# A change to a kernel

A Trainium2 kernel in raw Bass. Each change is traced through the code before it is run; then its result is given, and at the end why.

## The inputs

From the reference program:

~~~python
D_MODEL = 1024
BATCH = 1
SEQ = 512
DEPTH = 1
GRID_W = 64
CTX_LEN = 256
RET_HEADS = 4
RET_DK = 128
RET_DV = 128
RET_CHUNK = 128
GLA_HEADS = 4
GLA_DK = 64
GLA_DV = 128
GLA_RANK = 16
GLA_TAU = 16.0
GLA_CHUNK = 64
RET_WIDTH = RET_HEADS * RET_DV
GLA_WIDTH = GLA_HEADS * GLA_DV
D_MIX = RET_WIDTH + GLA_WIDTH
D_FF = 2816
N_MOD = 9
ROPE_BASE = 10000.0
EPS = 1e-6
IN_WIDTHS = (RET_HEADS * RET_DK, RET_HEADS * RET_DK, RET_WIDTH, RET_WIDTH,
             GLA_HEADS * GLA_DK, GLA_HEADS * GLA_DK, GLA_WIDTH, GLA_WIDTH, GLA_RANK, GLA_RANK)
IN_COLS = sum(IN_WIDTHS)
IN_SPLITS = tuple(int(v) for v in np.cumsum(IN_WIDTHS)[:-1])
N_ATTN_HEADS = 8
HEAD_DIM = 64
ATTN_WIDTH = N_ATTN_HEADS * HEAD_DIM
N_RG_BLOCKS = 8
RG_WIDTH = 512
RG_BLOCK = RG_WIDTH // N_RG_BLOCKS
MIX_WIDTH = ATTN_WIDTH + RG_WIDTH
IN_COLS_2 = 3 * ATTN_WIDTH + 2 * RG_WIDTH
DILATED_PATTERNS = ((128, 1), (512, 4), (2048, 16))
BAND_BLOCK = 64
ROPE_THETA = 10000.0
CONV_WIDTH = 4
RG_C = 8.0
def setup_inputs(seed=0):
    out = dict(first_inputs(seed))
    for name, value in second_inputs(seed + 1).items():
        if name != "x":
            out[name + "_2"] = value
    return out
def setup_inputs(seed=0):
    import zlib
    import numpy as np
    out = dict(_drawn_inputs(seed))
    spreads = {}
    factors = {'norm1_w': 5.843,
     'ret_norm_w': 6.61,
     'gla_norm_w': 6.976,
     'norm3_w': 6.271,
     'rg_a_b_2': 8.0,
     'rg_x_b_2': 8.0,
     'norm_cross_g_2': 8.0,
     'norm_mem_g_2': 6.988,
     'norm_mlp_g_2': 5.491}
    for name, (base, spread) in spreads.items():
        noise = np.random.default_rng([zlib.crc32(name.encode()), seed]).standard_normal(out[name].shape)
        drawn = base * np.exp(spread * noise) if base else spread * noise
        out[name] = jnp.asarray(drawn.astype(out[name].dtype))
    for name, factor in factors.items():
        out[name] = (out[name] * factor).astype(out[name].dtype)
    return out
~~~

## The kernel

This version passes the check below. Parts that the changes do not touch are left out, as marked.

~~~python
import math
from contextlib import ExitStack
import numpy as np
import concourse.bass as bass
from concourse import mybir
P = 128
D = 1024
KC = D // P
LAT, CTX = 512, 256
TOK = LAT + CTX
HALF = TOK // 2
DFF = 2816
FF = DFF // P
FF_GROUPS = (8, 8, 6)
assert sum(FF_GROUPS) == FF
DFF2 = 4096
NMOD = 9
# ... lines 18 to 20 left out
ADA_RING = 3
ADA_PE = 16
ADA_COLS = ADA_PE * P
# ... lines 24 to 42 stand in the diff
P_FFN1 = 0
P_WIN = P_FFN1 + N_FFN1
L1_OUTS = len(L1_SIZES) * KC
# ... lines 46 to 54 left out
VEC_WIDTHS = dict(norm1_w=8, norm2_w=8, norm3_w=8, final_norm_w=8, norm_mix_g_2=8, norm_cross_g_2=8, norm_mem_g_2=8,
                  norm_mlp_g_2=8, norm_final_g_2=8, ada_b=72, ret_norm_w=4, gla_norm_w=4, gla_gate_b_f=2,
                  gla_gate_b_b=2, conv_b_2=4, conv_w_2=16, rg_a_b_2=8, rg_x_b_2=8, rg_lambda_2=8)
VEC_AT, _n = {}, 0
for _k, _w in VEC_WIDTHS.items():
    VEC_AT[_k] = _n
    _n += _w
N_VEC = _n
# ... lines 63 to 92 left out
def build(nc, x_t, ctx_t, cond, ada_t, vecs, panels, lr_w, gate_w, decays, rope_grid, u_tab, level_masks, diag2, ident_h,
# ... lines 94 to 97 left out
    with ExitStack() as stack:
# ... lines 99 to 102 left out
        R_RAW, R_HI, R_LO, R_XL, R_XC, R_H, R_G = 0, 16 * KB, 32 * KB, 48 * KB, 64 * KB, 72 * KB, 120 * KB
        R_TMP, R_ADA, R_VEC = 168 * KB, 180 * KB, 202 * KB
# ... lines 105 to 114 left out
        g1_hi = at("g1_hi", 4 * TOK, R_G, f32r)
        g1_lo = at("g1_lo", 4 * TOK, R_G + 12 * KB, f32r)
        h32 = [at(f"h32_{kc}", TOK, R_G + (18 + 6 * (kc % 4) + 3 * (kc // 4)) * KB) for kc in range(KC)]
        t_hi = [at(f"t_hi{j}", 3 * HALF, R_G + 24 * KB + j * 4608, f32r) for j in range(4)]
        t_lo_at = [R_G + 42 * KB] + [R_MORE + j * 4608 for j in range(3)]
        t_lo = [at(f"t_lo{j}", 3 * HALF, t_lo_at[j], f32r) for j in range(4)]
        t32 = [at(f"t32_{j}", 3 * HALF, t_lo_at[j]) for j in range(4)]
# ... lines 122 to 126 left out
        prod = at("prod", 2 * TOK, R_TMP + 6 * KB)
# ... lines 128 to 135 left out
        mods = at("mods", 2 * NMOD * KC, R_VEC + 800)
        scales = at("scales", 5 * KC, R_VEC + 1408)
        gates = at("gates", 4 * KC, R_VEC + 1664)
# ... lines 139 to 237 left out
        ada_used = sem("ada_used")
# ... lines 239 to 243 left out
        act_chain, dve_chain = sem("act_chain"), sem("dve_chain")
        mods_ready = sem("mods_ready")
        silu_done, up_evac, ghi_done, g_ready, down_evac = (sem(n) for n in ("silu_done", "up_evac", "ghi_done", "g_ready", "down_evac"))
# ... lines 247 to 274 left out
        h32_done, t_sums, t_rounded, t_ready, t4_rounded, t4_ready = (
            sem(n) for n in ("h32_done", "t_sums", "t_rounded", "t_ready", "t4_rounded", "t4_ready"))
# ... lines 277 to 304 left out
        def vcol(name, j=0, n=1):
            return vec[:, VEC_AT[name] + j:VEC_AT[name] + j + n]
        def mod(row, part):
            c = (row * NMOD + part) * KC
            return mods[:, c:c + KC]
        class Norm:
            def __init__(self, n, T, A, B, last=False):
                self.n, self.T, self.A, self.B, self.last = n, T, A, B, last
                self.xn0 = {4: 3, 7: 4}.get(n, n) * KC
# ... lines 314 to 322 left out
        def md(row, part):
            return lambda kc: mods[:, (row * NMOD + part) * KC + kc:(row * NMOD + part) * KC + kc + 1]
        def vc(name):
            return lambda kc: vcol(name, kc)
        norms = [Norm(0, TOK, (sc(0), sc(1)), (md(0, 0), md(1, 0))),
                 Norm(1, TOK, (sc(2), sc(3)), (md(0, 3), md(1, 3))),
                 Norm(2, LAT, (sc(4),), (md(0, 6),)),
                 Norm(3, LAT, (vc("final_norm_w"),), None, True),
                 Norm(4, LAT, (sc(0),), None),
                 Norm(5, LAT, (vc("norm_cross_g_2"),), None),
                 Norm(6, LAT, (vc("norm_mlp_g_2"),), None),
                 Norm(7, LAT, (vc("norm_final_g_2"),), None, True)]
        H_BEFORE = [sum(8 for m in norms[:n] if not m.last) for n in range(9)]
        def hidden_groups():
            f, rows = 0, []
            f = FF
            for layer, (p0, T, sizes, gated) in ((1, (P_FFN2, LAT, FF_GROUPS, True)), (2, (P_MLP, LAT, (8,) * 4, False))):
                p, o = p0, L1_OUTS + (KC, 6 * KC)[layer - 1]
                for n, g in enumerate(sizes):
# ... lines 342 to 348 left out
        squares = [prod[:, 0:TOK], act_a[:, TOK:2 * TOK]]
        def ada_rows(k):
            return 2 * min(k, ADA_BOTH) + max(k - ADA_BOTH, 0)
# ... lines 352 to 362 stand in the diff
            return 4 * (m % 2) + 1
        def bank_y(m):
            return 4 * (m % 2) + 2
        def bank_z(m):
            return 4 * (m % 2) + 3
        def raw_block(m, row, half):
            c = (pair_panel(m) + row) % RING * PANEL + half * 512
# ... lines 370 to 381 left out
        def outputs_of(A):
            return (o_hi, o_lo) if A is SELF else (co_hi, co_lo)
        def attention_items(heads, q, k, v, dk, keys, n0, p0, s0):
            return dict(heads=heads, q=q, k=k, v=v, dk=dk, keys=keys, n0=n0, h0=p0, s0=s0, n=heads * LT)
# ... lines 386 to 391 left out
        def prob_cols(A, hd):
            if A is SELF:
# ... lines 394 to 397 left out
        def item(A, n):
            if A is SELF:
# ... lines 400 to 406 left out
        WIN_BANK = {n: 2 * (first % RING) for n, (_, first, _) in enumerate(WIN)}
# ... lines 408 to 417 left out
        def _(sp):
# ... lines 419 to 435 left out
            def ada_load(k):
                j = (k - ADA_PE) % ADA_RING
                if k >= ADA_PE + ADA_RING:
                    sp.wait_ge(ada_used, ada_rows(k - ADA_RING + 1))
                sp.dma_start(ada_w[:, j * D:(j + 1) * D], ada_t[k]).then_inc(ada_ready[j], 16)
            def first_panel(p):
                s = p % RING
# ... lines 443 to 452 stand in the diff
                    ada_load(k)
                late = [k for k in ADA_OF[st] if k - ADA_RING in ADA_OF[st]]
                for k in ADA_OF[st]:
                    if k not in late:
                        ada_load(k)
# ... lines 458 to 467 left out
        def _(pool):
# ... lines 469 to 494 left out
            def low_operand(m, j):
                if j < 6:
                    pool.wait_ge(s_hi, 6 * m + j + 1)
                else:
                    pool.wait_ge(hi_done, pair_panel(m) + 2)
# ... lines 500 to 505 left out
            low_part(1, 1)
            pool.wait_ge(h_ready, KC)
# ... lines 508 to 514 stand in the diff
                    low_part(d, L1_DOWN[n] + d)
            with pool.Fori(P_WIN // RING, P_WOUT // RING) as i:
                for s in range(RING):
# ... lines 518 to 527 left out
        def _(act):
            chain = [0]
            def link(ins):
                chain[0] += 1
                ins.then_inc(act_chain, 1)
                act.wait_ge(act_chain, chain[0])
            def round_panel(s, turn, p_done=None):
                act.wait_ge(raw_ready[s], turn * 16)
                if p_done is not None:
# ... lines 537 to 539 left out
            def round_ahead(p0, i, c):
                q = p0 + c + 2
                round_panel(q % RING, i + (q // RING + 1), i * RING + (q - RING))
            def square(m, kc):
                if m.n == 0:
                    act.wait_ge(x_loaded, 32)
                else:
                    act.wait_ge(down_evac, x_final(m.n) + kc + 1)
# ... lines 548 to 553 left out
            def scaled_hi(m, kc):
                act.wait_ge(down_evac, x_final(m.n) + kc + 1)
# ... lines 556 to 560 left out
            def square_both(kc):
# ... lines 562 to 564 left out
                plain, scaled = (act_a[:, 0:LAT], prod[:, TOK:TOK + LAT]) if kc == 0 else (a[:, 0:LAT] for a in squares)
                act.activation(plain, x, ACT.Square).then_inc(sq_ready, 1)
                act.activation(scaled, x, ACT.Square, scale=vcol("final_norm_w", kc)).then_inc(sq_ready, 1)
# ... lines 568 to 573 left out
            def memory_hi():
                for kc in range(KC):
                    act.activation(h_hi[:, KC * LAT + kc * CTX:KC * LAT + (kc + 1) * CTX], x_ctx[:, kc * CTX:(kc + 1) * CTX], ACT.Copy,
                                   scale=vcol("norm_mem_g_2", kc)).then_inc(mem_hi, 1)
# ... lines 578 to 583 left out
            def norm(m):
# ... lines 585 to 594 left out
                for kc in range(KC):
                    act.wait_ge(xn_ready, m.xn0 + kc + 1)
                    b = (kc % 2) * TOK
                    for j, (_, n, c0, _) in enumerate(m.segs()):
                        o = h_hi[:, m.at(kc, c0):m.at(kc, c0) + n]
                        if m.B is None:
                            ins = act.activation(o, prod[:, b + c0:b + c0 + n], ACT.Copy)
                        else:
                            ins = act.activation(o, prod[:, b + c0:b + c0 + n], ACT.Identity, bias=m.B[j](kc))
                    ins.then_inc(hhi_done, 1)
                    if m.n == 0:
                        for j, (_, n, c0, _) in enumerate(m.segs()):
                            ins = act.activation(h32[kc][:, c0:c0 + n], prod[:, b + c0:b + c0 + n], ACT.Identity, bias=m.B[j](kc))
# ... lines 608 to 610 left out
            def hidden_up(G):
# ... lines 612 to 614 left out
                def hidden(i, early=False):
                    for u in range(f_per):
# ... lines 617 to 622 left out
                        if not G["gated"]:
                            act.wait_ge(up_evac, f + 3)
                            act.activation(prod[:, b:b + T], act_a[:, b:b + T], ACT.Square)
                            act.activation(g_hi[:, ds(fo, T)], act_a[:, b:b + T], ACT.Square).then_inc(ghi_done, 1)
                            continue
                        act.wait_ge(panel_done, done(G["p_up"] + i * RING + u * per_f))
                        act.wait_ge(up_evac, f + 1)
# ... lines 630 to 632 left out
                        act.wait_ge(up_evac, f + 3)
                        act.activation(g_hi[:, ds(fo, T)], prod[:, b:b + T], ACT.Copy).then_inc(ghi_done, 1)
# ... lines 635 to 639 left out
            def first_rounded(f):
                act.wait_ge(panel_done, done(2 * f))
                act.wait_ge(up_evac, f + 2)
                act.activation(columns_of(act_a, 0, TOK), outputs(4 * (f % 2), TOK), ACT.Silu).then_inc(silu_done, 1)
# ... lines 644 to 662 stand in the diff
                else:
                    act.wait_ge(panel_done, done(p - 1))
                ins = act.activation(half_slot(whi, j), operand(m, j), ACT.Copy)
                if j < 6:
                    ins.then_inc(s_hi, 1)
                else:
                    ins.then_inc(hi_done, 2)
            def round_next(m, j):
                if not last_pair(m):
                    round_operand(m + 1, j)
                    return
                d = {1: 0, 3: 1, 5: 2, 6: 3}.get(j)
                if d is not None:
                    q = L1_DOWN[pair_group(m)] + d
                    round_panel(q % RING, q // RING + 1)
            def pair_products(m):
# ... lines 679 to 695 left out
                round_next(m, 4)
                act.wait_ge(prod_done, 6 * m + 6)
                round_next(m, 5)
# ... lines 699 to 705 stand in the diff
                act.activation(g1_hi[:, c + HALF:c + TOK], v, ACT.Copy).then_inc(ghi_done, 1)
            def first_layer():
                for f in range(L1_SIZES[0]):
                    first_rounded(f)
                act.wait_ge(panel_done, done(L1_DOWN[0] - 1))
                for e in range(2):
                    act.activation(late_halves(h_hi, e), t4[e][:, :].rearrange("p (k n) -> p k n", k=2), ACT.Copy).then_inc(t4_rounded, 1)
# ... lines 713 to 723 stand in the diff
                for o in range(2, KC):
                    square(norms[1], o)
            def hidden_down(G):
# ... lines 727 to 732 left out
            def outputs_and_squares(p0, m):
# ... lines 734 to 737 left out
                for o in range(KC):
                    q = p0 + o + 2
# ... lines 740 to 763 left out
            def gate_step(n):
# ... lines 765 to 769 left out
                elif 2 <= n < 6:
# ... lines 771 to 774 left out
                    for b in range(2):
                        ins = act.activation(gate_y[:, b * HALF:(b + 1) * HALF], bank(1 + 4 * hp + 2 * b, HALF), ACT.Identity,
                                             bias=vcol(("gla_gate_b_f", "gla_gate_b_b")[d], hp))
# ... lines 778 to 781 left out
            def round_for(p0, p1, first, n_p):
                for q in range(p0 + first + (2 if first == 0 else 3), min(p0 + first + n_p + 3, p1 + 2)):
# ... lines 784 to 1034 left out
            def merged(A, c):
                act.wait_ge(a_values, 2 * c + 2 if A is SELF else A["h0"] + c + 1)
# ... lines 1037 to 1126 left out
        def _(dve):
            chain = [0]
            def link(ins):
                chain[0] += 1
                ins.then_inc(dve_chain, 1)
                dve.wait_ge(dve_chain, chain[0])
            def ada_products(k, w, rows, rows_done):
                for r in range(rows):
                    dve.wait_ge(ada_used, rows_done + r)
                    dve.scalar_tensor_tensor(out=ada_prod[:, :], in0=w, scalar=1.0, in1=cond_b[:, r * D:(r + 1) * D], op0=ALU.mult,
                                             op1=ALU.mult, accum_out=mods[:, r * NMOD * KC + k:r * NMOD * KC + k + 1]).then_inc(ada_used, 1)
            def ada_chunk(k):
                s = (k - ADA_PE) % ADA_RING
                dve.wait_ge(ada_ready[s], ((k - ADA_PE) // ADA_RING + 1) * 16)
                ada_products(k, ada_w[:, s * D:(s + 1) * D], 2 if k < ADA_BOTH else 1, ada_rows(k))
            def add_bias(parts, rows):
                n = (parts[1] - parts[0]) * KC
                for r in range(rows):
                    c = (r * NMOD + parts[0]) * KC
                    link(dve.tensor_tensor(mods[:, c:c + n], mods[:, c:c + n], vcol("ada_b", parts[0] * KC, n), ALU.add))
            def norm_scale(j, row, part, w):
                link(dve.scalar_tensor_tensor(scales[:, j * KC:(j + 1) * KC], mod(row, part), 1.0, vcol(w, 0, KC), ALU.add, ALU.mult))
            def add_squares(m, kc):
                if kc == KC - 1 and m.apart:
                    dve.sem_inc(sum_done, 1)
                    return
                dve.wait_ge(sq_ready, m.n * KC + kc + 1)
                if kc >= 2:
                    dve.wait_ge(sum_done, m.n * (KC - 1) + kc - 1)
                dve.tensor_tensor(act_a[:, 0:m.T], act_a[:, 0:m.T], squares[kc % 2][:, 0:m.T], ALU.add).then_inc(sum_done, 1)
            def add_both(kc):
# ... lines 1158 to 1161 left out
                dve.tensor_tensor(prod[:, TOK:TOK + LAT], prod[:, TOK:TOK + LAT], squares[1][:, 0:LAT], ALU.add).then_inc(sum_done, 1)
# ... lines 1163 to 1184 left out
            def norm(m):
# ... lines 1186 to 1188 left out
                for kc in range(KC + 1):
                    if kc < KC:
# ... lines 1191 to 1193 left out
                        for j, (xs, n, c0, _) in enumerate(m.segs()):
                            o = xs[:, kc * n:(kc + 1) * n] if m.last else prod[:, b + c0:b + c0 + n]
# ... lines 1196 to 1198 left out
                    if kc > 0 and not m.last:
# ... lines 1200 to 1203 left out
                        for j, (_, n, c0, _) in enumerate(m.segs()):
                            sl = slice(m.at(k, c0), m.at(k, c0) + n)
                            src = prod[:, b + c0:b + c0 + n]
                            if m.B is None:
# ... lines 1208 to 1213 left out
            def mix_weights():
                dve.tensor_tensor(scales[:, 0:KC], vcol("final_norm_w", 0, KC), vcol("norm_mix_g_2", 0, KC), ALU.mult)
# ... lines 1216 to 1219 left out
            def memory_lo():
                for kc in range(KC):
                    dve.wait_ge(mem_hi, kc + 1)
                    sl, src = slice(KC * LAT + kc * CTX, KC * LAT + (kc + 1) * CTX), x_ctx[:, kc * CTX:(kc + 1) * CTX]
                    ins = dve.scalar_tensor_tensor(h_lo[:, sl], src, vcol("norm_mem_g_2", kc), h_hi[:, sl].bitcast(f32), ALU.mult, ALU.subtract)
# ... lines 1225 to 1228 left out
            def final_rows():
                dve.wait_ge(rstd_ready, 5)
                for kc in range(KC):
                    x = x_lat[:, kc * LAT:(kc + 1) * LAT]
                    dve.scalar_tensor_tensor(x, x, vcol("final_norm_w", kc), bank(3), ALU.mult, ALU.mult).then_inc(xn_ready, 1)
            def hidden_up(G):
# ... lines 1235 to 1237 left out
                with dve.Fori(0, G["g"] // f_per) as i:
                    for u in range(f_per):
# ... lines 1240 to 1245 left out
                        if G["gated"]:
                            dve.tensor_tensor(columns_of(prod, b, T), columns_of(act_a, b, T), outputs(4 * u + 2, T), ALU.mult).then_inc(up_evac, 1)
                        else:
                            dve.scalar_tensor_tensor(act_a[:, b:b + T], outputs(2 * u, T), 0.0, r_rows[:, :], ALU.max, ALU.mult)\
                                .then_inc(up_evac, 1)
                        dve.wait_ge(ghi_done, f + 1)
                        fo = (i * f_per + u) * TOK
                        dve.tensor_tensor(g_lo[:, ds(fo, T)], prod[:, b:b + T], g_hi[:, ds(fo, T)].bitcast(f32), ALU.subtract)\
# ... lines 1254 to 1262 stand in the diff
                    link(dve.tensor_tensor(d1, b1[:, HALF:TOK], b1[:, 0:HALF], ALU.subtract))
                    dve.tensor_tensor(d3, b2[:, HALF:TOK], b1[:, HALF:TOK], ALU.subtract)
                    link(dve.tensor_tensor(d2, b2[:, HALF:TOK], d1, ALU.subtract))
                    dve.tensor_tensor(d4, b2[:, 0:HALF], d2, ALU.subtract).then_inc(t_sums, 1)
            def token_low(j):
                dve.wait_ge(t_rounded, j + 1)
                dve.tensor_tensor(t_lo[j][:, :], t32[j][:, :], t_hi[j][:, :].bitcast(f32), ALU.subtract).then_inc(t_ready, 1)
            def first_output(f):
                dve.wait_ge(panel_done, done(2 * f + 1))
                dve.wait_ge(silu_done, f + 1)
                dve.tensor_tensor(columns_of(prod, 0, TOK), columns_of(act_a, 0, TOK), outputs(4 * (f % 2) + 2, TOK), ALU.mult).then_inc(up_evac, 1)
                dve.wait_ge(ghi_done, f + 1)
                sl = slice(f * TOK, (f + 1) * TOK)
                dve.tensor_tensor(g1_lo[:, sl], prod[:, 0:TOK], g1_hi[:, sl].bitcast(f32), ALU.subtract).then_inc(g_ready, 1)
            def weight_sums(m, part):
                a11, a12, a21, a22 = (raw_block(m, r, c) for r, c in ((0, 0), (0, 1), (1, 0), (1, 1)))
                if part == 0:
                    p = pair_panel(m)
# ... lines 1281 to 1286 left out
                elif part == 1:
                    dve.wait_ge(s_lo, 6 * m + 1)
                    dve.wait_ge(s_made, 4 * m + 2)
                    dve.tensor_tensor(a11, a21, a11, ALU.subtract).then_inc(s_made, 1)
                else:
                    dve.wait_ge(s_lo, 6 * m + 4)
# ... lines 1293 to 1299 stand in the diff
                dve.tensor_tensor(v, v, up_b[:, HALF:TOK], ALU.mult).then_inc(up_evac, 1)
                dve.wait_ge(g1_rounded, m + 1)
                dve.tensor_tensor(g1_lo[:, c:c + HALF], x, g1_hi[:, c:c + HALF].bitcast(f32), ALU.subtract)
                dve.wait_ge(ghi_done, f + 1)
                dve.tensor_tensor(g1_lo[:, c + HALF:c + TOK], v, g1_hi[:, c + HALF:c + TOK].bitcast(f32), ALU.subtract).then_inc(g_ready, 1)
# ... lines 1305 to 1315 left out
            def first_down(n, o):
                c, q = o % RING, L1_DOWN[n] + o // 2
                if o % 2 == 0:
                    dve.wait_ge(out_half, 4 * n + o // 2 + 1)
                else:
                    dve.wait_ge(panel_done, done(q))
                dve.wait_ge(down_evac, n * KC + o + 1)
# ... lines 1323 to 1330 stand in the diff
                for d in range(4):
                    if ada[d] is not None:
                        ada_chunk(ada[d])
                    if d == 1 and nxt is not None:
                        weight_sums(nxt, 1)
                    if d == 3 and nxt is not None:
# ... lines 1337 to 1370 stand in the diff
                        .then_inc(t4_ready, 1)
# ... lines 1372 to 1380 stand in the diff
                        for k in ada[:1]:
                            ada_chunk(k)
                        if not last_pair(m):
                            weight_sums(m + 1, 1)
# ... lines 1385 to 1391 stand in the diff
                def output(o, c):
                    dve.wait_ge(panel_done, done(G["p_down"] + o))
                    dve.wait_ge(down_evac, G["o0"] + o + 1)
                    if G["gated"]:
                        ins = add(x_lat[:, ds(o * LAT, LAT)], bank(2 * c), gates[:, ds(o + 3 * KC, 1)])
# ... lines 1397 to 1399 left out
                    ins.then_inc(down_evac, 1)
# ... lines 1401 to 1404 left out
                if G["last"]:
                    for o in range(KC):
# ... lines 1407 to 1409 left out
                        elif o:
                            add_squares(norms[(3, 7)[G["layer"] - 1]], o)
# ... lines 1412 to 1433 left out
            def residual(p0, o0, gate, m):
                for o in range(KC):
                    dve.wait_ge(panel_done, done(p0 + o))
                    dve.wait_ge(down_evac, o0 + o + 1)
                    dst = x_lat[:, o * LAT:(o + 1) * LAT]
                    if gate is None:
                        ins = dve.tensor_tensor(dst, bank(2 * (o % RING)), dst, ALU.add)
                    else:
                        ins = dve.scalar_tensor_tensor(dst, bank(2 * (o % RING)), gates[:, gate * KC + o:gate * KC + o + 1], dst, ALU.mult, ALU.add)
                    ins.then_inc(down_evac, 1)
                    if m.late:
                        dve.wait_ge(down_evac, x_final(m.n) + o + 1)
                        scaled_lo(m, o)
                    if o:
                        add_squares(m, o)
            def head_norm_step(j, t):
# ... lines 1450 to 1453 left out
                elif t == 3:
# ... lines 1455 to 1719 left out
            def attention(A):
# ... lines 1721 to 1723 left out
                for n in range(A["n"] + 1):
# ... lines 1725 to 1747 left out
                    if A is SELF and n % 8 == 6 and n >= 16:
                        low_output(A, n // 8 - 2)
                    if A is CROSS and n % LT == LT - 1 and n >= LT:
                        low_output(A, n // LT - 1)
                for c in range(2 if A is SELF else HEADS - 1, HEADS):
# ... lines 1753 to 1758 left out
            def rg_convolution(c):
                dve.wait_ge(win2_evac, c + 1)
                u_in, o = ru[:, c * LAT:(c + 1) * LAT], uc[:, c * LAT:(c + 1) * LAT]
                w = [vcol("conv_w_2", 4 * k + c) for k in range(4)]
                link(dve.tensor_scalar(o, u_in, w[2], vcol("conv_b_2", c), ALU.mult, ALU.add))
# ... lines 1764 to 1795 left out
            dve.sem_inc(up_evac, 2)
            dve.sem_inc(g_ready, 2)
            dve.sem_inc(down_evac, KC)
# ... lines 1799 to 1801 left out
            dve.sem_inc(ada_used, 2 * ADA_PE)
            for kc in range(1, KC):
                add_squares(norms[0], kc)
            token_factors(norms[0])
            dve.wait_ge(ada_mods, 1)
            for r in range(2):
                c = r * NMOD * KC
                src = bank(4).rearrange("p (q j x) -> p j q x", q=4, j=ADA_TILES)[:, :, :, r]
                link(dve.tensor_tensor(mods[:, c:c + ADA_PE].rearrange("p (j q) -> p j q", q=4), src,
                                       vcol("ada_b", 0, ADA_PE).rearrange("p (j q) -> p j q", q=4), ALU.add))
            norm_scale(0, 0, 1, "norm1_w")
# ... lines 1813 to 1826 stand in the diff
            gla()
            residual(P_WOUT, L1_OUTS, 2, norms[2])
            norm(norms[2])
            mix_weights()
            for G in GROUPS[0:3]:
# ... lines 1832 to 1838 left out
                elif G["n"] == 1:
# ... lines 1840 to 1849 left out
            for c in range(RING):
                dve.wait_ge(panel_done, done(P_CO + c))
                for o in (2 * c, 2 * c + 1):
                    dve.wait_ge(down_evac, L1_OUTS + 5 * KC + o + 1)
                    dst = x_lat[:, o * LAT:(o + 1) * LAT]
                    dve.tensor_tensor(dst, bank(o), dst, ALU.add).then_inc(down_evac, 1)
                for o in (2 * c, 2 * c + 1):
                    dve.wait_ge(down_evac, x_final(6) + o + 1)
                    scaled_lo(norms[6], o)
                for o in (2 * c, 2 * c + 1):
                    if o:
                        add_squares(norms[6], o)
# ... lines 1862 to 1868 left out
        def _(pe):
# ... lines 1870 to 1873 left out
            def panel_product(s, banks, act_hi, act_lo, cols, n_k=KC, ready=None, off=0, at_=h_at):
                for kc in range(n_k):
                    if ready is not None:
# ... lines 1877 to 1879 left out
                    for j, (wt, a) in enumerate(order):
# ... lines 1881 to 1884 left out
            def first_pair(p0, banks, h_base, cols, at_=h_at, hi=h_hi, lo=h_lo, late=None):
                for c in range(2):
                    pe.wait_ge(lo_done, p0 + c + 1)
# ... lines 1888 to 1963 left out
            def rounded_first(s, cols, at_):
                pe.wait_ge(hi_done, s + 1)
                for part, (wt, acts) in enumerate(((whi, (h_hi, h_lo)), (wlo, (h_hi,)))):
                    if part:
                        pe.wait_ge(lo_done, s + 1)
                    for kc in range(KC):
                        w = slice(s * PANEL + kc * P, s * PANEL + (kc + 1) * P)
                        for j, a in enumerate(acts):
# ... lines 1972 to 1975 left out
            def first_product(m, j):
                p = pair_panel(m)
# ... lines 1978 to 1982 left out
                for kc in range(4):
                    w = slice(j * 512 + kc * P, j * 512 + (kc + 1) * P)
                    if j in (1, 2, 4):
                        q = {4: 0, 1: 1, 2: 2}[j] * HALF
                        a_hi, a_lo = (t[kc][:, q:q + HALF] for t in (t_hi, t_lo))
# ... lines 1988 to 1990 left out
                    for e, (wt, a) in enumerate(((whi, a_hi), (whi, a_lo), (wlo, a_hi))):
# ... lines 1992 to 1994 left out
                    ins.then_inc(prod_done, 1)
                else:
# ... lines 1997 to 2004 stand in the diff
                    pe.wait_ge(t_ready, 4)
                first_product(m, 0)
# ... lines 2007 to 2017 left out
            def first_down(n):
                g, f_end = L1_SIZES[n], sum(L1_SIZES[:n + 1])
                def chunk(d, e, kc):
                    w = slice(d * PANEL + e * 512 + kc * P, d * PANEL + e * 512 + (kc + 1) * P)
                    for j, (wt, a) in enumerate(((whi, g1_hi), (whi, g1_lo), (wlo, g1_hi))):
# ... lines 2023 to 2026 left out
                for d in range(4):
                    pe.wait_ge(lo_done, L1_DOWN[n] + d + 1)
# ... lines 2029 to 2037 left out
                    if d > 1:
                        pe.wait_ge(down_evac, KC + n * KC + 2 * (d - 2) + 2)
# ... lines 2040 to 2046 left out
            def first_layer():
# ... lines 2048 to 2050 left out
                for p in range(3, L1_DOWN[0]):
                    pe.wait_ge(lo_done, p + 1)
                    if p % 2 == 0:
                        pe.wait_ge(up_evac, p // 2 + 1)
# ... lines 2055 to 2061 stand in the diff
                cols = halves(G["T"])
                at_ = h_at
                per_f = 2 if G["gated"] else 1
                f_per = RING // per_f
                def panel(i, s):
                    u = s // per_f
                    if s % per_f == 0:
                        pe.wait_ge(up_evac, G["f0"] + i * f_per + u + 1)
                        pe.wait_ge(down_evac, G["o0"] + KC - (2 if u == 0 else 0))
                    pe.wait_ge(lo_done, G["p_up"] + i * RING + s + 1)
                    panel_product(s, 2 * s, h_hi, h_lo, cols, at_=at_).then_inc(panel_done, 1)
                if G["n"] == 0:
                    if G["layer"] == 2:
                        pe.wait_ge(down_evac, x_final(6) + 3)
# ... lines 2076 to 2084 left out
            def hidden_down(G):
                cols = halves(G["T"])
                f_end = G["f0"] + G["g"] + 2
                with pe.Fori(0, KC // RING) as i:
                    for c in range(RING):
                        pe.wait_ge(up_evac, f_end - (1 if c < 2 else 0))
                        pe.wait_ge(down_evac, G["o0"] + i * RING + c + RING + 1)
# ... lines 2092 to 2111 left out
            def gate_step(n):
                if n == 1:
                    pe.wait_ge(lr_lo_done, 1)
                    for kc in range(KC):
                        w = slice(kc * LR_COLS, (kc + 1) * LR_COLS)
                        for j, (wt, a) in enumerate(((lr_hi, h_hi), (lr_hi, h_lo), (lr_lo, h_hi))):
# ... lines 2118 to 2121 left out
                elif 2 <= n < 6:
# ... lines 2123 to 2281 left out
            def input_projection2():
                pe.wait_ge(down_evac, x_final(4) + 6)
# ... lines 2284 to 2310 left out
            def scores(A, n):
# ... lines 2312 to 2315 left out
                if n >= 4:
                    pe.wait_ge(a_max if A is SELF else a_exp, A["n0"] + n - 3)
# ... lines 2318 to 2377 left out
            def cross_queries():
                pe.wait_ge(down_evac, x_final(5) + 6)
# ... lines 2380 to 2391 left out
            def residual(p0, o0, a_hi, a_lo, n_k, ready):
                with pe.Fori(0, KC // RING) as i:
                    for c in range(RING):
                        pe.wait_ge(down_evac, o0 + i * RING + c + RING + 1)
                        pe.wait_ge(lo_done, p0 + i * RING + c + 1)
# ... lines 2397 to 2584 left out
~~~

## The check

Each version is built for the chip and then run in the instruction-level simulator with its race detector on. The run must end, and the outputs must be finite and agree with the reference within bounds. A version can fail by a data race, a semaphore race, a deadlock, NaN or inf, wrong values, a read of memory that it has not written, or a refusal by the build. The simulator fills memory that was never written with NaN and refuses most reads of bytes that still belong to an earlier tile. The race detector takes semaphore waits and drains, with what follows from them, as order. Queue order serves between TensorE's matmuls and transposes, except in the row-tile case below; on another engine it does not order a compute instruction's write after an earlier compute instruction's read, whatever the distance. It also counts as data races, when nothing orders them, two engines on one PSUM bank and 32-partition quadrant, reads included; two matmuls from different row tiles of one tiling mode into one bank and quadrant; and two Pool instructions in which different Q7 cores both read or both write the same 16 partitions, the cores being counted from each operand's start partition. A wait on an engine's compute instruction covers its earlier compute instructions. Most reads of SBUF or PSUM bytes last written under another tensor's name are refused, padding included.

## Change 1, to the kernel above

~~~diff
--- before.py
+++ after.py
@@ -24,19 +24,20 @@
 ADA_TILES = ADA_COLS // 512
 ADA_BOTH = 40
 N_FFN = sum(2 * g + KC for g in FF_GROUPS)
-L1_SIZES = (4, 4, 4, 4, 4, 2)
+L1_SIZES = (4, 4, 4, 4, 2, 4)
 assert sum(L1_SIZES) == FF
-L1_UP = [12 * n for n in range(len(L1_SIZES))]
-L1_DOWN = [12 * n + 2 * g for n, g in enumerate(L1_SIZES)]
+L1_UP = [sum(2 * g + 4 for g in L1_SIZES[:n]) for n in range(len(L1_SIZES))]
+L1_DOWN = [L1_UP[n] + 2 * g for n, g in enumerate(L1_SIZES)]
+PAIR0 = [sum(L1_SIZES[1:n]) for n in range(len(L1_SIZES))]
 N_FFN1 = L1_DOWN[-1] + 4
 PAIRS = FF - L1_SIZES[0]
 STAGES = [("f", f) for f in range(L1_SIZES[0])] + [("d", 0)]
 for _n in range(1, len(L1_SIZES)):
-    STAGES += [("m", 4 * (_n - 1) + _u) for _u in range(L1_SIZES[_n])] + [("d", _n)]
+    STAGES += [("m", PAIR0[_n] + _u) for _u in range(L1_SIZES[_n])] + [("d", _n)]
 ADA_OF = {}
 _k = ADA_PE
 for _s in STAGES:
-    _c = 2 if _s[0] == "f" or _s[0] == "m" and _s[1] < 16 else 4 if _s[0] == "d" and 1 <= _s[1] <= 4 else 0
+    _c = 2 if _s[0] != "d" else 4 if 1 <= _s[1] <= 3 else 0
     ADA_OF[_s] = list(range(_k, _k + _c))
     _k += _c
 assert _k == NMOD * KC
@@ -352,11 +353,13 @@
         def x_final(n):
             return L1_OUTS + {1: 0, 2: 1, 3: 4, 4: 4, 5: 5, 6: 6, 7: 10}[n] * KC
         def pair_group(m):
-            return 1 + m // 4
+            return max(n for n in range(1, len(L1_SIZES)) if PAIR0[n] <= m)
+        def pair_unit(m):
+            return m - PAIR0[pair_group(m)]
         def pair_panel(m):
-            return L1_UP[pair_group(m)] + 2 * (m % 4)
+            return L1_UP[pair_group(m)] + 2 * pair_unit(m)
         def last_pair(m):
-            return m % 4 == L1_SIZES[pair_group(m)] - 1
+            return pair_unit(m) == L1_SIZES[pair_group(m)] - 1
         def bank_x(m):
             return 4 * (m % 2)
         def bank_v(m):
@@ -443,10 +446,19 @@
                 if p >= RING:
                     sp.wait_ge(lo_done, p - RING + 1)
                     sp.dma_start(raw[:, s * PANEL:(s + 1) * PANEL], panels[p]).then_inc(raw_ready[s], 16)
+            for p in range(2 * L1_SIZES[0]):
+                first_panel(p)
+                for k in {3: (0, 1, 2), 5: (3, 4), 7: (5, 6)}.get(p, ()):
+                    ada_load(ADA_PE + k)
+            first_panel(L1_DOWN[0])
+            first_panel(L1_DOWN[0] + 1)
+            ada_load(ADA_PE + 7)
+            first_panel(L1_DOWN[0] + 2)
+            first_panel(L1_DOWN[0] + 3)
             late = []
-            for st in STAGES:
+            for st in STAGES[L1_SIZES[0] + 1:]:
                 kind, n = st
-                p0 = 2 * n if kind == "f" else L1_DOWN[n] if kind == "d" else pair_panel(n)
+                p0 = L1_DOWN[n] if kind == "d" else pair_panel(n)
                 for p in range(p0, p0 + (4 if kind == "d" else 2)):
                     first_panel(p)
                 for k in late:
@@ -508,7 +520,7 @@
             for p in range(2, L1_UP[1]):
                 low_part(p % RING, p)
             for n in range(1, len(L1_SIZES)):
-                for m in range(4 * (n - 1), 4 * (n - 1) + L1_SIZES[n]):
+                for m in range(PAIR0[n], PAIR0[n] + L1_SIZES[n]):
                     for j in range(7):
                         low_operand(m, j)
                 for d in range(4):
@@ -644,19 +656,19 @@
                 for c in range(2):
                     q = 2 * f + 4 + c
                     round_panel(q % RING, q // RING + 1, q - RING)
-                if f == 0:
-                    act.wait_ge(t_sums, 4)
-                    for j in range(4):
-                        act.activation(t_hi[j][:, :], t32[j][:, :], ACT.Copy).then_inc(t_rounded, 1)
                 act.wait_ge(up_evac, f + 3)
                 act.activation(g1_hi[:, f * TOK:(f + 1) * TOK], prod[:, 0:TOK], ACT.Copy).then_inc(ghi_done, 1)
+                if f < 2:
+                    act.wait_ge(t_sums, 2 * f + 2)
+                    for j in (2 * f, 2 * f + 1):
+                        act.activation(t_hi[j][:, :], t32[j][:, :], ACT.Copy).then_inc(t_rounded, 1)
             def round_operand(m, j):
                 p = pair_panel(m)
                 if j in (0, 5):
                     act.wait_ge(raw_ready[(p + (j > 0)) % RING], (p // RING + 1) * 16)
                 elif j != 3:
                     act.wait_ge(s_made, 4 * m + {1: 1, 4: 2, 2: 3, 6: 4}[j])
-                if m % 4 == 0:
+                if pair_unit(m) == 0:
                     act.wait_ge(panel_done, done(p - 4 + j // 2))
                 elif j < 6:
                     act.wait_ge(prod_done, 6 * (m - 1) + j + 1)
@@ -699,7 +711,7 @@
                 act.wait_ge(panel_done, done(pair_panel(m) + 1))
                 act.activation(v, v, ACT.Silu).then_inc(silu_done, 1)
                 round_next(m, 6)
-                c = m % 4 * TOK
+                c = pair_unit(m) * TOK
                 act.wait_ge(p1_made, m + 1)
                 act.activation(g1_hi[:, c:c + HALF], x, ACT.Copy).then_inc(g1_rounded, 1)
                 act.wait_ge(up_evac, L1_SIZES[0] + m + 3)
@@ -713,11 +725,11 @@
                 for j in range(7):
                     round_operand(0, j)
                 for n in range(1, len(L1_SIZES)):
-                    for m in range(4 * (n - 1), 4 * (n - 1) + L1_SIZES[n]):
+                    for m in range(PAIR0[n], PAIR0[n] + L1_SIZES[n]):
                         pair_products(m)
                     if n + 1 < len(L1_SIZES):
                         for j in range(7):
-                            round_operand(4 * n, j)
+                            round_operand(PAIR0[n + 1], j)
                 for c in range(2):
                     round_panel((P_WIN + c) % RING, (P_WIN + c) // RING + 1, P_WIN + c - RING)
                     square(norms[1], c)
@@ -1254,9 +1266,9 @@
                             .then_inc(g_ready, 1)
             def add(dst, src, gate):
                 return dve.scalar_tensor_tensor(dst, src, gate, dst, ALU.mult, ALU.add)
-            def token_differences():
+            def token_differences(j0, j1):
                 dve.wait_ge(h32_done, KC)
-                for j in range(4):
+                for j in range(j0, j1):
                     b1, b2 = h32[j], h32[j + 4]
                     d1, d3, d2 = (t32[j][:, q * HALF:(q + 1) * HALF] for q in range(3))
                     d4 = t4[j // 2][:, j % 2 * HALF:(j % 2 + 1) * HALF]
@@ -1293,7 +1305,7 @@
                     dve.wait_ge(s_made, 4 * m + 3)
                     dve.tensor_tensor(a12, a12, a11, ALU.subtract).then_inc(s_made, 1)
             def pair_tail(m):
-                c = m % 4 * TOK
+                c = pair_unit(m) * TOK
                 x, v = bank(bank_x(m), HALF), bank(bank_v(m), HALF)
                 f = L1_SIZES[0] + m
                 dve.wait_ge(silu_done, f + 1)
@@ -1323,8 +1335,17 @@
                 add(x_lat[:, o * LAT:o * LAT + HALF], bank(2 * c, HALF), gates[:, o:o + 1])
                 add(x_lat[:, o * LAT + HALF:(o + 1) * LAT], bank(2 * c + 1, LAT - HALF), gates[:, o:o + 1])
                 add(x_ctx[:, o * CTX:(o + 1) * CTX], bank(2 * c + 1, CTX, LAT - HALF), gates[:, o + KC:o + KC + 1]).then_inc(down_evac, 1)
+            def second_norm_vectors():
+                dve.wait_ge(ada_used, ada_rows(NMOD * KC))
+                add_bias((3, 9), 1)
+                link(dve.tensor_tensor(mods[:, 72 + 24:72 + 40], mods[:, 72 + 24:72 + 40], vcol("ada_b", 24, 16), ALU.add))
+                norm_scale(2, 0, 4, "norm2_w")
+                norm_scale(3, 1, 4, "norm2_w")
+                norm_scale(4, 0, 7, "norm3_w")
+                link(dve.tensor_copy(gates[:, 2 * KC:3 * KC], mod(0, 5)))
+                link(dve.tensor_scalar(gates[:, 3 * KC:4 * KC], mod(0, 8), 0.5, None, ALU.mult))
             def group_outputs(n):
-                nxt = 4 * n if n + 1 < len(L1_SIZES) else None
+                nxt = PAIR0[n + 1] if n + 1 < len(L1_SIZES) else None
                 ada = ADA_OF["d", n] + [None] * 4
                 if nxt is not None:
                     weight_sums(nxt, 0)
@@ -1337,34 +1358,36 @@
                         weight_sums(nxt, 2)
                     for o in (2 * d, 2 * d + 1):
                         first_down(n, o)
-                        if n + 1 == len(L1_SIZES) and o:
-                            add_squares(norms[1], o)
+                        if nxt is None and o > 1:
+                            add_squares(norms[1], o - 1)
+                    if nxt is None and d == 1:
+                        second_norm_vectors()
+                if nxt is None:
+                    add_squares(norms[1], KC - 1)
             def first_layer():
-                token_differences()
+                a = ADA_PE
+                token_differences(0, 2)
                 dve.wait_ge(cond_ready, 1)
-                for f in range(L1_SIZES[0]):
-                    a, b = ADA_OF["f", f]
-                    ada_chunk(a)
-                    if f == 0:
-                        first_output(f)
-                        ada_chunk(b)
-                        token_low(0)
-                        token_low(1)
-                    elif f == 1:
-                        first_output(f)
-                        ada_chunk(b)
-                        token_low(2)
-                        token_low(3)
-                    elif f == 2:
-                        ada_chunk(b)
-                        first_output(f)
-                    else:
-                        ada_chunk(b)
-                        dve.wait_ge(ada_used, ada_rows(24))
-                        add_bias((2, 3), 2)
-                        for r in range(2):
-                            link(dve.tensor_scalar(gates[:, r * KC:(r + 1) * KC], mod(r, 2), 0.5, None, ALU.mult))
-                        first_output(f)
+                ada_chunk(a)
+                first_output(0)
+                token_differences(2, 4)
+                ada_chunk(a + 1)
+                token_low(0)
+                ada_chunk(a + 2)
+                first_output(1)
+                token_low(1)
+                ada_chunk(a + 3)
+                token_low(2)
+                ada_chunk(a + 4)
+                first_output(2)
+                token_low(3)
+                for k in range(5, 8):
+                    ada_chunk(a + k)
+                dve.wait_ge(ada_used, ada_rows(24))
+                add_bias((2, 3), 2)
+                for r in range(2):
+                    link(dve.tensor_scalar(gates[:, r * KC:(r + 1) * KC], mod(r, 2), 0.5, None, ALU.mult))
+                first_output(3)
                 for e in range(2):
                     dve.wait_ge(t4_rounded, e + 1)
                     dve.tensor_tensor(late_halves(h_lo, e), t4[e][:, :].rearrange("p (k n) -> p k n", k=2), late_halves(h_hi, e).bitcast(f32), ALU.subtract)\
@@ -1372,9 +1395,9 @@
                 dve.wait_ge(t4_ready, 2)
                 group_outputs(0)
                 for n in range(1, len(L1_SIZES)):
-                    for m in range(4 * (n - 1), 4 * (n - 1) + L1_SIZES[n]):
+                    for m in range(PAIR0[n], PAIR0[n] + L1_SIZES[n]):
                         ada = ADA_OF["m", m]
-                        if m % 4:
+                        if pair_unit(m):
                             pair_tail(m - 1)
                         if not last_pair(m):
                             weight_sums(m + 1, 0)
@@ -1385,7 +1408,7 @@
                         for k in ada[1:]:
                             ada_chunk(k)
                         pair_sums_of(m)
-                    pair_tail(4 * (n - 1) + L1_SIZES[n] - 1)
+                    pair_tail(PAIR0[n] + L1_SIZES[n] - 1)
                     group_outputs(n)
             def hidden_down(G):
                 T = G["T"]
@@ -1813,14 +1836,6 @@
             norm_scale(1, 1, 1, "norm1_w")
             norm(norms[0])
             first_layer()
-            dve.wait_ge(ada_used, ada_rows(NMOD * KC))
-            add_bias((3, 9), 1)
-            link(dve.tensor_tensor(mods[:, 72 + 24:72 + 40], mods[:, 72 + 24:72 + 40], vcol("ada_b", 24, 16), ALU.add))
-            norm_scale(2, 0, 4, "norm2_w")
-            norm_scale(3, 1, 4, "norm2_w")
-            norm_scale(4, 0, 7, "norm3_w")
-            link(dve.tensor_copy(gates[:, 2 * KC:3 * KC], mod(0, 5)))
-            link(dve.tensor_scalar(gates[:, 3 * KC:4 * KC], mod(0, 8), 0.5, None, ALU.mult))
             norm(norms[1])
             input_projection()
             retention()
@@ -1997,8 +2012,8 @@
                     ins.then_inc(panel_done, 2)
             def first_products(m):
                 n = pair_group(m)
-                if m % 4 < 2:
-                    pe.wait_ge(down_evac, KC * n + (6 if m % 4 == 0 else 8))
+                if pair_unit(m) < 2:
+                    pe.wait_ge(down_evac, KC * n + (6 if pair_unit(m) == 0 else 8))
                 else:
                     pe.wait_ge(g_ready, L1_SIZES[0] + m - 2 + 3)
                 if m == 0:
@@ -2055,7 +2070,7 @@
                     panel_product(p % RING, 2 * (p % RING), h_hi, h_lo, cols, at_=hidden_at).then_inc(panel_done, 1)
                 first_down(0)
                 for n in range(1, len(L1_SIZES)):
-                    for m in range(4 * (n - 1), 4 * (n - 1) + L1_SIZES[n]):
+                    for m in range(PAIR0[n], PAIR0[n] + L1_SIZES[n]):
                         first_products(m)
                     first_down(n)
             def hidden_up(G, h_base):
~~~

### Trace

1. Hunks in diff order.
- Constants: `L1_SIZES` becomes (4,4,4,4,2,4); `L1_UP`, `L1_DOWN`, `PAIR0`, `STAGES` and `ADA_OF` are recomputed.
- `pair_group`, `pair_unit`, `pair_panel`, `last_pair`: index helpers.
- SP: a hand-written load order for panels 0..11 and ada chunks 16..23, then `STAGES[5:]`.
- Pool: loop ranges.
- Act `first_rounded`: the rounding of `t_hi` is split, two for f=0 and two for f=1, after the `g1_hi` write; the wait becomes `t_sums >= 2*f+2`.
- Act `round_operand`, `pair_products`, `first_layer`: indices.
- DVE `token_differences(j0, j1)`: split in two calls.
- DVE `pair_tail`, `group_outputs`: `add_squares` one output later, and `second_norm_vectors` moved inside.
- DVE `first_layer`: new order. The removed block after it reappears as `second_norm_vectors`.
- PE: indices in `first_products` and `first_layer`.

2. Constants. `L1_UP` = 0,12,24,36,48,56 and `L1_DOWN` = 8,20,32,44,52,64. `N_FFN1` = 68, as before (64+4). All are multiples of 4, so the ring slots keep their phase. `PAIR0` = 0,0,4,8,12,14, all even, so `m % 2` still equals the unit's parity. Ada: 4·2 + 18·2 + 3·4 = 56 = 72−16, so the assert holds.

3. Does SP's new order deadlock? Loads 16..18 are free. Load 19 waits for chunk 16 and load 20 for chunk 17, both before panels 6 and 7. DVE runs chunk 16, `first_output(0)`, the differences, then chunk 17. `first_output(0)` needs `ghi_done` 1, and Act reaches that after rounding panels 4 and 5, which SP loads before load 19. Loads 21 and 22 wait for chunks 18 and 19. Chunk 19 follows `first_output(1)`, which needs Act to round panels 6 and 7, already issued. Load 23 waits for chunk 20, which precedes `first_output(2)`; panels 8 and 9 are already loaded. Panels 10 and 11 then come for f=3. No cycle appears.

4. Later ada trips. m0 has chunks 24,25; d1 32..35; d3 56..59; m12 60,61; m14 64,65; m17 70,71. Load 35 is late and goes after panels 24,25, waiting for chunk 32, the first in `group_outputs(1)`. Load 64 waits for chunk 61. These close.

5. Group 4 to 5 on PE. Unit 0 of m=14 waits for `down_evac` 40+6 = 46: outputs 0..5 of group 4 are evacuated, leaving only 6 and 7 on banks 4..7, while m=14 uses banks 0..3. Unit 1 waits for 48. For unit 2 (m=16), `g_ready >= 4+16-2+3 = 21`, which is f=18 with the offset 2. `round_operand(14, j)` waits for panels 52 + j//2. This closes on the printed lines. Host packing of the panels is left out.

6. The tail. `add_squares(norms[1], o-1)` comes after `first_down(5, o)` for o = 2..7, with kc=7 at the end, so kc runs 1..7 in order. It needs Act's square of kc, which needs `down_evac` 48+kc+1, already given. `second_norm_vectors` waits for all ada rows; chunk 71 was done in m17. It writes scales 16..39 and gates 16..31, while `first_down` reads gates 0..15. Act's later bias reads follow `xn_ready` from DVE. This closes.

7. The split differences. Can Act overwrite something that the second call still reads? Addresses relative to `R_G`, in KB: `h32[kc]` lies at 18 + 6·(kc%4) + 3·(kc//4), each TOK·4 = 3 KB. So h32_0 18–21, h32_4 21–24, h32_1 24–27, h32_5 27–30, h32_2 30–33, h32_6 33–36, h32_3 36–39, h32_7 39–42. `t_hi[j]` lies at 24 + 4.5·j, each 3·384·4 = 4608 bytes: t_hi0 24–28.5, t_hi1 28.5–33, t_hi2 33–37.5, t_hi3 37.5–42.
   t_hi0 falls on h32_1 and h32_5, whose reads j=1 finished. t_hi1 covers 30–33, all of h32_2, which `token_differences(2, 4)` reads as `b1` at j=2.

8. The order of those two. Act at f=0: `act.wait_ge(up_evac, f + 3)`, write `g1_hi`, `ghi_done` +1, then `act.wait_ge(t_sums, 2 * f + 2)`, that is 2, then `t_hi[0]` and `t_hi[1]`. The two t_sums increments come from j=0 and j=1 in `token_differences(0, 2)`, before `first_output(0)`. DVE: the product raises `up_evac` to 3, `dve.wait_ge(ghi_done, 1)`, the `g1_lo` subtract, then the j=2 reads `b1[:, HALF:TOK]` and `b1[:, 0:HALF]`. `ghi_done` comes before the `t_hi` writes on Act, so it orders neither side against the other. `link` uses only `dve_chain`. In the old code Act waited for `t_sums` 4, after every read of h32; that wait is gone.

9. Could another edge close it? Act's `t_hi[1]` write would need a DVE signal issued after the j=2 reads. The first such is `t_sums` 3, and Act waits for it only at f=1. DVE's reads would have to precede the write, yet nothing printed between makes Act wait; `act.wait_ge(up_evac, 3)` is satisfied before the reads. The pair is unordered. Timing is close too: Act copies 1152 elements into t_hi0, then starts t_hi1, while DVE does a 768-element subtract and then starts j=2. The Trainium skill describes the engines as independent processors whose unsynchronised access to one memory is a real hazard.

10. The second half: at f=1 Act waits for `t_sums` 4, so t_hi2 and t_hi3 come after all h32 reads. The writes of `t32[2..3]` at `R_MORE` do not touch t_hi. `g1_lo` f=0 covers 12–15 and f=1 15–18, below h32. Only t_hi1 against h32_2 stays open.

11. Weighing. The scheduling and index changes hold on the printed lines. The write of `t_hi[1]` over `h32[2]` has no semaphore path against DVE's j=2 reads on any schedule, so a data race is forecast first. If Act ran ahead, the read would meet bytes under another name, or wrong values would follow; both depend on timing, whereas the missing order does not.

Verdict before the run: it fails with a data race (chance of passing: 4 in 100).

### Result

The version failed with a data race.

~~~text
RaceCondition: Single-core race (core 0)
READ(h32_2_62) without proper synchronization with prior op WRITE(t_hi1_69) which is Activation instruction #65, but this READ is only synchronized with Activation instructions through #63.
Prior Instruction I-1074 : ACT Activation out=[dt.float32r@t_hi1_69_set:[[1152, 128], [1, 1152]]] in=[dt.float32@t32_1_77_set:[[1152, 128], [1, 1152]], 0, 1, 0] func=ActivationFunctionType.Copy  update:S[t_rounded]++1
Current Instruction I-3946 : DVE TensorTensor wait:S[h32_done]>=8 out=[dt.float32@t32_2_78_set:[[1152, 128], [1, 384]]] in=[dt.float32@h32_2_62_set+384:[[768, 128], [1, 384]], dt.float32@h32_2_62_set:[[768, 128], [1, 384]]] op=AluOpType.subtract  update:S[dve_chain]++1
~~~

## Trying a fix

Steps 7 to 9 found this fault: I-1074, Activation #65, writes `t_hi[1]`, while DVE's I-3946, synchronized only through #63, reads `h32[2]` at j=2. Act's f=0 wait must count `t_sums` 3; f=1 still needs 4, so `f + 3` serves both.

~~~diff
--- before.py
+++ after.py
@@ -660,5 +660,5 @@
                 act.activation(g1_hi[:, f * TOK:(f + 1) * TOK], prod[:, 0:TOK], ACT.Copy).then_inc(ghi_done, 1)
                 if f < 2:
-                    act.wait_ge(t_sums, 2 * f + 2)
+                    act.wait_ge(t_sums, f + 3)
                     for j in (2 * f, 2 * f + 1):
                         act.activation(t_hi[j][:, :], t32[j][:, :], ACT.Copy).then_inc(t_rounded, 1)
~~~

`t_sums` 3 follows every read of `h32[2]` and `h32[6]`, and `t_hi[1]` ends at 33 KB, below `h32[6]` and `h32[3]`. No deadlock is expected: `first_output(0)` needs only `ghi_done` 1, given before the wait, and j=2 needs nothing more from Act. The split stays. The remaining risk is a hidden second fault, in the left-out placement of `t4` and `R_MORE` or in the moved tail. A pass is more likely than not. Chance of passing: 80 in 100.

The patched version passed the check.

The run confirms the cause and, in the simulator only, since no chip run was made, the cure. The split stays, but `t_hi[0]`, which `t_sums` 2 already frees, now waits for 3 as well, which is more order than that copy needs. A wait for 3 placed between the two f=0 copies would spare it. The forecast's "needs only `ghi_done` 1" is incomplete: `first_output(0)` also waits for `panel_done` and `silu_done` 1, both given before Act's new wait.

## Why change 1 failed

The rule that decides is the check's: only semaphore waits and drains, with what follows from them, order two engines, and a wait for a count that an engine's compute instructions give covers, of that engine's compute instructions, only those that gave the counted increments and those that it ran before them. `t_sums` 2 is given at j=1, so it covers none of the j=2 reads. The old `act.wait_ge(t_sums, 4)` came after every `h32` read and so also guarded the reuse of that memory. A chip would be exposed too: the Trainium skill's architecture overview calls unsynchronised access to one memory a real hazard. A chip run: not run.

The trace in hindsight. The forecast was right. Steps 7 and 8 decided it, and step 9 rightly finds no wait that holds Act back until the j=2 reads. In the reported order the read came second, yet the check failed on the missing order, as step 11 expected, and not on the bytes read.

The patched version settles the doubts about SP's load order in step 3, the group change in step 5 and the moved vectors in step 6 for the simulator, since its repair leaves those parts alone. Step 5 left the host packing of the panels out of the argument, and the printed lines do not show it. Step 10's statement that the writes at `R_MORE` do not touch `t_hi` also rests on a left-out line, the value of `R_MORE`; the passing run raises nothing against it.

To carry over. When a producer loop is split in two and its consumer's semaphore threshold is lowered to match, map the consumer's destination bytes against the inputs that the second part still reads, since the old full-count wait may also have guarded reuse of that memory.
